# A change to a kernel

A Trainium2 kernel in raw Bass. Each change is traced through the code before it is run; then its result is given, and at the end why.

## The inputs

From the reference program:

~~~python
D_MODEL = 1024
BATCH = 1
SEQ = 512
DEPTH = 2
DEC_BATCH = 1
DEC_SEQ = 32
PAST_LEN = 256
CHUNK = 64
Q_BLOCK = 128
EPS = 1e-6
H_A = 8
A_NOPE = 64
A_ROPE = 32
A_V = 64
Q_LORA = 384
KV_LORA = 256
ROPE_THETA = 10000.0
H_B = 8
D_B = 64
H_C = 8
D_C = 64
H_IDX = 8
D_IDX = 64
TOPK_MAX = 256
NUM_BUCKETS = 32
MAX_DISTANCE = 256
N_BRANCH = 3
MIX_W = 512
D_FF = 2816
IN_SPLITS = (Q_LORA, KV_LORA, A_ROPE,
             H_B * D_B, H_B * D_B, H_B * D_B,
             H_C * D_C, D_C, D_C, H_IDX * D_IDX, D_IDX, H_IDX,
             D_MODEL, D_MODEL, D_MODEL)
IN_OFFSETS = tuple(int(o) for o in np.cumsum(IN_SPLITS)[:-1])
N_IN = int(sum(IN_SPLITS))
kernel_name = 'hybrid_mla_stickbreak_dsa_stream'
_drawn_inputs = setup_inputs
def setup_inputs(seed: int = 0) -> dict:
    key = jax.random.key(seed)
    ks = jax.random.split(key, 24)
    def nrm(k, shape, scale):
        return jax.random.normal(k, shape, jnp.float32) * scale
    def gain(k, shape):
        return 1.0 + 0.02 * jax.random.normal(k, shape, jnp.float32)
    return {
        'x_prompt': nrm(ks[0], (BATCH, SEQ, D_MODEL), 1.0),
        'x_sample': nrm(ks[1], (DEC_BATCH, DEC_SEQ, D_MODEL), 1.0),
        'cache_mla_ckv': nrm(ks[2], (DEPTH, DEC_BATCH, PAST_LEN, KV_LORA), 1.0),
        'cache_mla_krope': nrm(ks[3], (DEPTH, DEC_BATCH, PAST_LEN, A_ROPE), 1.0),
        'cache_sb_k': nrm(ks[4], (DEPTH, DEC_BATCH, PAST_LEN, H_B, D_B), 1.0),
        'cache_sb_v': nrm(ks[5], (DEPTH, DEC_BATCH, PAST_LEN, H_B, D_B), 1.0),
        'cache_dsa_k': nrm(ks[6], (DEPTH, DEC_BATCH, PAST_LEN, D_C), 1.0),
        'cache_dsa_v': nrm(ks[7], (DEPTH, DEC_BATCH, PAST_LEN, D_C), 1.0),
        'cache_dsa_kidx': nrm(ks[8], (DEPTH, DEC_BATCH, PAST_LEN, D_IDX), 1.0),
        'rel_bias': nrm(ks[9], (NUM_BUCKETS, H_C), 0.3),
        'ffn_pre_gain': gain(ks[10], (DEPTH, 2, D_MODEL)),
        'w_ffn_up': nrm(ks[11], (DEPTH, 2, D_MODEL, 2 * D_FF), D_MODEL ** -0.5),
        'w_ffn_down': nrm(ks[12], (DEPTH, 2, D_FF, D_MODEL), D_FF ** -0.5),
        'ffn_post_gain': gain(ks[13], (DEPTH, 2, D_MODEL)),
        'mix_pre_gain': gain(ks[14], (DEPTH, D_MODEL)),
        'w_in': nrm(ks[15], (DEPTH, D_MODEL, N_IN), D_MODEL ** -0.5),
        'mla_q_norm': gain(ks[16], (DEPTH, Q_LORA)),
        'w_mla_uq': nrm(ks[17], (DEPTH, Q_LORA, H_A * (A_NOPE + A_ROPE)), Q_LORA ** -0.5),
        'mla_kv_norm': gain(ks[18], (DEPTH, KV_LORA)),
        'w_mla_ukv': nrm(ks[19], (DEPTH, KV_LORA, H_A * (A_NOPE + A_V)), KV_LORA ** -0.5),
        'w_branch': nrm(ks[20], (DEPTH, N_BRANCH, MIX_W, D_MODEL), MIX_W ** -0.5),
        'w_o': nrm(ks[21], (DEPTH, D_MODEL, D_MODEL), D_MODEL ** -0.5),
        'mix_post_gain': gain(ks[22], (DEPTH, D_MODEL)),
    }
def setup_inputs(seed=0):
    import zlib
    import numpy as np
    out = dict(_drawn_inputs(seed))
    spreads = {}
    factors = {'mla_q_norm': 6.367, 'mla_kv_norm': 2.973}
    for name, (base, spread) in spreads.items():
        noise = np.random.default_rng([zlib.crc32(name.encode()), seed]).standard_normal(out[name].shape)
        drawn = base * np.exp(spread * noise) if base else spread * noise
        out[name] = __import__('jax').numpy.asarray(drawn.astype(out[name].dtype))
    for name, factor in factors.items():
        out[name] = (out[name] * factor).astype(out[name].dtype)
    return out
~~~

## The kernel

This version passes the check below. Parts that the changes do not touch are left out, as marked.

~~~python
import math
from contextlib import ExitStack
import numpy as np
import concourse.bass as bass
from concourse import mybir
F32 = mybir.dt.float32
F32R = mybir.dt.float32r
BF16 = mybir.dt.bfloat16
ALU = mybir.AluOpType
ACT = mybir.ActivationFunctionType
AX_X = mybir.AxisListType.X
P = 128
# ... lines 13 to 19 left out
NBLK = SEQ // QB
# ... lines 21 to 58 left out
N_HP = 4
N_BP = N_HP * NBLK
N_BU = N_BP + 3
# ... lines 62 to 91 left out
def build(nc, d):
    with ExitStack() as ctx:
# ... lines 94 to 119 left out
        arena = sb("arena", [P, ARENA])
# ... lines 121 to 185 left out
        S = {n: sem(n) for n in (
# ... lines 187 to 189 left out
            "sb_sp_ready", "sb_cum", "sb_later", "sb_a_ready", "sb_pv", "sb_out", "s_done", "bias_ready", "probs_ready",
# ... lines 191 to 205 left out
        def soft_plus(u):
            if u >= N_BP:
                return sb_s[:, :, 512 + P * (u - N_BP):512 + P * (u - N_BP) + P]
# ... lines 209 to 212 left out
        def stick_weights(u):
            i = u % 4
            at = P * (i * (i + 1) // 2)
            return sb_a[:, :, at:at + P * (i + 1)] if u < N_BP else sb_a[:, :, P * (u - N_BP):P * (u - N_BP) + P]
# ... lines 217 to 423 left out
        def _(pe):
# ... lines 425 to 697 left out
            def branch_b(l):
                nb, npv = l * N_BU, l * (N_BP + 1)
                rows = (NEW, P, P)
                def scores(u):
                    bank = pair_bank(u)
                    pe.wait_ge(S["sb_a_ready"], nb + u + 1)
                    if u < N_BP:
# ... lines 705 to 713 left out
                    else:
                        kt = 2 - (u - N_BP)
                        m, k0 = rows[u - N_BP], SEQ + P * kt
# ... lines 717 to 726 left out
                def cumulate(u):
                    bank = pair_bank(u)
                    pe.wait_ge(S["sb_sp_ready"], nb + u + 1)
                    if u < N_BP:
                        i = u % 4
                        w = P * (i + 1)
                        if i >= 2:
                            pe.wait_ge(S["sb_later"], l * 2 * N_HP + 2 * (u // 4) + i - 1)
# ... lines 735 to 738 left out
                    else:
                        m = rows[u - N_BP]
                        alone(pe)
                        for e in range(2):
                            for v in range(N_BP, u):
                                m2 = rows[v - N_BP]
# ... lines 745 to 762 left out
                for v in range(N_BU + 3):
# ... lines 764 to 767 left out
                    if 0 <= v - 3 < N_BP:
# ... lines 769 to 772 left out
                for h in range(H):
                    r = 64 * (h % 2)
                    for u in (N_BU - 1, N_BU - 2, N_BU - 3):
                        m, kt = rows[u - N_BP], 2 - (u - N_BP)
                        ins = mm(PS[r:r + 64, 4, 32 * (h // 2):32 * (h // 2) + 32], VB[0:m, 4 + kt, DH * h:DH * h + DH],
                                 stick_weights(u)[0:m, h % 2, 32 * (h // 2):32 * (h // 2) + 32],
                                 start=u == N_BU - 1, stop=u == N_BP, skip_group_check=True)
# ... lines 780 to 883 left out
        def _(act):
# ... lines 885 to 1089 left out
            def branch_b(l):
                nb, st, npv = l * N_BU, l * 2 * N_BU, l * (N_BP + 1)
# ... lines 1092 to 1094 left out
                def extent(u):
                    return (P, P * (u % 4 + 1)) if u < N_BP else (rows[u - N_BP], P)
# ... lines 1097 to 1107 left out
                def weights(u):
                    m, w = extent(u)
                    act.wait_ge(S["sb_cum"], nb + u + 1)
                    if u >= 4:
                        act.wait_ge(S["sb_pv"], npv + (u - 3 if u < N_BP else N_BP - 2) + 1)
# ... lines 1113 to 1123 left out
                act.wait_ge(S["sb_pv"], npv + N_BP + 2)
# ... lines 1125 to 1178 left out
        def _(dve):
# ... lines 1180 to 1229 left out
                    V.scalar_tensor_tensor(out=xT[:, k, :], in0=y[:, k, :], scalar=0.5 if half else 1.0, in1=xT[:, k, :],
                                           op0=ALU.mult, op1=ALU.add).then_inc(S["xnew"], 1)
                scale(0)
                scale(1)
                add(0)
                add(1)
                if then:
                    dve.wait_ge(S["xnew"], 8 + l * 24 + n_y * 8 + 1)
                    then(0)
                for k in range(2, KD):
                    scale(k)
                    if then:
                        dve.wait_ge(S["xnew"], 8 + l * 24 + n_y * 8 + k)
                        then(k - 1)
                    add(k)
                if then:
                    dve.wait_ge(S["xnew"], 8 + l * 24 + n_y * 8 + KD)
                    then(KD - 1)
            def filled(l, u, turn):
                dve.wait_ge(done[u], l * T_LAYER + turn + 1)
            def ffn(l, t0, pre, post, n_y, then):
                q = l * 2 + n_y // 2
                invert(l, pre)
                halves = lambda v: v.rearrange("p (a b) -> p a b", a=2)
                def gated(f, j):
                    g, up = gate_s[:, j, :], unit(1)[:, :, 0:HALF]
                    filled(l, 0, t0 + f)
                    dve.wait_ge(vacated[1], l * T_LAYER + t0 + f + 1)
                    V.tensor_tensor(halves(g), unit(0)[:, :, 0:HALF], halves(rstd[:]), ALU.mult).then_inc(vacated[0], 1)
                    dve.wait_ge(S["silu_done"], q * KF + f + 1)
                    V.tensor_tensor(g, g, rstd[:], ALU.mult).then_inc(S["gate_step"], 1)
                    hi = act_h[:, bass.ds(f, 1)].rearrange("p o n -> p (o n)")
                    lo = act_l[:, bass.ds(f, 1)].rearrange("p o n -> p (o n)")
                    filled(l, 1, t0 + f)
                    dve.wait_ge(S["gate_step"], q * 3 * KF + f * 3 + 1)
                    V.tensor_tensor(halves(hi), halves(g), up, ALU.mult).then_inc(S["gate_step"], 1)
                    V.tensor_tensor(halves(g), halves(g), up, ALU.mult).then_inc(S["gate_step"], 1)
                    dve.wait_ge(S["gate_step"], q * 3 * KF + f * 3 + 3)
                    V.tensor_tensor(lo, g, hi.bitcast(F32), ALU.subtract).then_inc(vacated[1], 1)
                alone(dve)
                with dve.Fori(0, KF // 2) as i:
                    gated(i * 2, 0)
                    gated(i * 2 + 1, 1)
                post_norm(l, post, y_f, True, n_y, then)
            def mixer(l):
                pre_norm(l, "mix", 1, u_norm_m, u_lm)
                for dst, src in ((ident_r, ident), (sb_mask_r, sb_mask), (chunk_mask_r, chunk_mask)):
                    V.tensor_copy(dst[:], src).then_inc(S["masks_ready"], 1)
                i = 0
                for s in range(1, 5):
                    w = MASK_W[s]
                    a = acc[:, ACC_AT[s]:ACC_AT[s] + w]
                    for h in range(H):
                        dve.wait_ge(S["idx_rel"], l * 32 + i + 3)
                        if h == 0:
                            V.tensor_scalar(a, rel[:, i % 2, 0:w], wI[:, s, h:h + 1], None, ALU.mult).then_inc(S["idx_acc"], 1)
                        else:
                            dve.wait_ge(S["idx_acc"], l * 32 + i + 2)
                            V.scalar_tensor_tensor(out=a, in0=rel[:, i % 2, 0:w], scalar=wI[:, s, h:h + 1], in1=a, op0=ALU.mult,
                                                   op1=ALU.add).then_inc(S["idx_acc"], 1)
                        i += 1
                dve.wait_ge(S["idx_acc"], l * 32 + 34)
                for s in range(1, 4):
                    w = MASK_W[s]
                    ins = V.memset(acc[0:CHUNK, ACC_AT[s] + w - CHUNK:ACC_AT[s] + w], LOWEST)
                link(l, ins)
                link(l, V.memset(msk[:, 0:P], 0.0))
                link(l, V.memset(msk[0:CHUNK, CHUNK:P], -BIG))
                select(l, 1, 1)
                select(l, 2, 2)
                rotate_keys(l)
                invert(l, "q")
                for k in range(KQ):
                    V.scalar_tensor_tensor(out=ql[:, k, :], in0=ql[:, k, :], scalar=g_of(l, 24 + k), in1=rstd[:],
                                           op0=ALU.mult, op1=ALU.mult).then_inc(S["lat_ready"], 1)
                invert(l, "kv", rstd_kv)
                for k in range(KKV):
                    for a, b, c in ((0, SEQ, 0), (KEY_NEW, NKEY, SEQ)):
                        V.scalar_tensor_tensor(out=ckv[:, k, a:b], in0=ckv[:, k, a:b], scalar=g_of(l, 27 + k),
                                               in1=rstd_kv[:, c:c + b - a], op0=ALU.mult, op1=ALU.mult).then_inc(S["lat_ready"], 1)
# ... lines 1310 to 1316 stand in the diff
                    for e, (name, dst) in enumerate(((f"qr{g}", qAr[:, g, :]), (f"qs{g}", rope_t))):
                        u = TILE[name] % 2
                        filled(l, u, turn_of(name))
                        V.tensor_tensor(a2(dst), unit(u)[:, :, 0:HALF], a2(ropes[:, e, :]), ALU.mult).then_inc(vacated[u], 1)
                    for name in (f"qr{g}", f"qs{g}"):
                        dve.wait_ge(vacated[TILE[name] % 2], l * T_LAYER + turn_of(name) + 3)
                    V.tensor_tensor(qAr[:, g, :], qAr[:, g, :], rope_t, ALU.add).then_inc(S["qr_ready"], 1)
                    dve.wait_ge(S["qr_ready"], l * 2 + g + 1)
                attend(l, 0)
                attend(l, 1)
                dve.wait_ge(S["branch_out"], l * N_PAIR + N_PAIR + 2)
                V.tensor_copy(o_h[2][:], qC).then_inc(S["split_c"], 1)
                dve.wait_ge(S["split_c"], l * 2 + 1)
                V.tensor_tensor(o_l[2][:], qC, o_h[2][:].bitcast(F32), ALU.subtract).then_inc(S["split_c"], 1)
                for m in range(2 * KD, N_MERGE):
                    merge(l, m)
                post_norm(l, "mix_post", y_m, False, 1, lambda k: split_input(l, "pre_b", 2, k))
            def merge(l, m):
                halves = lambda v: v.rearrange("p (a b) -> p a b", a=2)
                ph, n = m // KD, m % KD
                if m == 0:
                    dve.wait_ge(S["x_saved"], 16 * (l + 1))
                dve.wait_ge(S["gate_out"], l * N_MERGE + m + 2)
                dve.wait_ge(S["br_done"], l * N_MERGE + m + 1)
                V.scalar_tensor_tensor(out=halves(merged[:, n, :] if ph == 0 else mt), in0=halves(gate_t), scalar=1.0,
                                       in1=unit(3 if ph < 2 else 1)[:, :, 0:HALF], op0=ALU.add, op1=ALU.mult).then_inc(S["br_out"], 1)
                if ph == 0:
                    return
                dve.wait_ge(S["br_out"], l * N_MERGE + m + 2)
                if ph == 1:
                    V.tensor_tensor(merged[:, n, :], merged[:, n, :], mt, ALU.add).then_inc(S["merge_step"], 1)
                    dve.wait_ge(S["merge_step"], l * 3 * KD + n + 1)
                    return
                V.tensor_tensor(merged_h[:, n, :], merged[:, n, :], mt, ALU.add).then_inc(S["merge_step"], 1)
                V.tensor_tensor(mt, merged[:, n, :], mt, ALU.add).then_inc(S["merge_step"], 1)
                dve.wait_ge(S["merge_step"], l * 3 * KD + KD + 2 * n + 2)
                V.tensor_tensor(merged_l[:, n, :], mt, merged_h[:, n, :].bitcast(F32), ALU.subtract).then_inc(S["merge_ready"], 1)
                dve.wait_ge(S["merge_ready"], l * KD + n + 1)
            def select_round(l, s, r):
                w, k = MASK_W[s], (TOPK if s < 4 else TOPK_S)
                src = acc[:, ACC_AT[s]:ACC_AT[s] + w] if r == 0 else topw[:, 0:w]
                link(l, V.max(m8[:], src))
                if r < k // 8 - 1:
                    link(l, V.match_replace(topw[:, 0:w], m8[:], src, LOWEST))
            def select(l, s, n):
                for r in range((TOPK if s < 4 else TOPK_S) // 8):
                    select_round(l, s, r)
                select_last(l, s, n)
            def select_last(l, s, n):
                w, k = MASK_W[s], (TOPK if s < 4 else TOPK_S)
                a = acc[:, ACC_AT[s]:ACC_AT[s] + w]
                wk, eq, cu = topw[:, 0:w], eqv[:, 0:w], cum[:, 0:w]
                link(l, V.tensor_scalar(wk, a, m8[:, 7:8], None, ALU.is_gt))
                link(l, V.tensor_reduce(cnt[:, 0:1], wk, AX_X, ALU.add))
                link(l, V.tensor_scalar(cnt[:, 1:2], cnt[:, 0:1], -1.0, float(k), ALU.mult, ALU.add))
                link(l, V.tensor_scalar(eq, a, m8[:, 7:8], None, ALU.is_equal))
                link(l, V.tensor_tensor_scan(cu, eq, eq, 0.0, ALU.add, ALU.max))
                link(l, V.scalar_tensor_tensor(out=cu, in0=cu, scalar=cnt[:, 1:2], in1=eq, op0=ALU.is_le, op1=ALU.mult))
                link(l, V.tensor_tensor(wk, wk, cu, ALU.add))
                V.tensor_scalar(msk[:, MASK_AT[s]:MASK_AT[s] + w], wk, -1.0, BIG, ALU.add, ALU.mult).then_inc(S["sel_ready"], 1)
                dve.wait_ge(S["sel_ready"], l * 4 + n)
                alone(dve)
            def rotate_keys(l):
                dve.wait_ge(S["ropes_in"], 16)
                for name in ("kr", "krs"):
                    dve.wait_ge(vacated[TILE[name] % 2], l * T_LAYER + turn_of(name) + 3)
                link(l, V.tensor_tensor(kr_raw[:, 1, :], kr_raw[:, 1, :], ropes[:, 1, :], ALU.mult))
                V.tensor_tensor(rope_t, kr_raw[:, 0, :], ropes[:, 0, :], ALU.mult).then_inc(S["rope_step"], 1)
                dve.wait_ge(S["rope_step"], l * 3 + 1)
                for a, b, c in ((0, SEQ, 0), (KEY_NEW, NKEY, SEQ)):
                    V.tensor_tensor(kr[:, a:b], rope_t[:, c:c + b - a], kr_raw[:, 1, c:c + b - a], ALU.add).then_inc(S["rope_step"], 1)
                dve.wait_ge(S["rope_step"], l * 3 + 3)
            def branch_b(l):
                nb = l * N_BU
                rows = (NEW, P, P)
                for at in (0, 896):
                    ins = V.memset(sb_s[:, :, at:at + P], 0.0)
                link(l, ins)
                for u in range(N_BU):
                    m, w = (P, P * (u % 4 + 1)) if u < N_BP else (rows[u - N_BP], P)
                    dve.wait_ge(S["sb_soft"], nb + u + 1)
                    if u >= 3:
                        dve.wait_ge(S["sb_cum"], nb + (u - 2 if u < N_BP else N_BP - 1))
                    V.scalar_tensor_tensor(out=soft_plus(u)[0:m], in0=PS[0:m, pair_bank(u):pair_bank(u) + 2, 0:w], scalar=0.0,
                                           in1=sb_e[u % 2][0:m, :, 0:w], op0=ALU.max, op1=ALU.add).then_inc(S["sb_sp_ready"], 1)
                    if u < N_BP and u % 4 in (1, 2):
                        before = sb_s[:, :, 0:256] if u % 4 == 1 else sb_s[:, :, 896:1280]
                        n = l * 2 * N_HP + 2 * (u // 4) + u % 4
                        dve.wait_ge(S["sb_sp_ready"], nb + u + 1)
# ... lines 1406 to 1413 stand in the diff
                def bias(i):
                    p, s, e = UNITS[i]
                    w = keys(s)[1]
                    x = PS[:, score_bank(c, i), 0:w]
                    dve.wait_ge(S["s_done"], n0 + i + 1)
                    dve.wait_ge(S["probs_ready"], n0 + i + 2)
                    if c == 1:
                        h = 2 * p + e
                        if s == 0:
                            if h < 4:
                                dve.wait_ge(S["t5_in01"], (l * 4 + 4) * 16)
                            else:
                                dve.wait_ge(S[f"t5_in{h // 2}"], (l * 2 + 2) * 16)
                        if s == 4 and e == 0:
                            dve.wait_ge(S["t5s_in"], (l * 8 + 8) * 16)
                        t5 = T5[:, h % 4, 384 - P * s:384 - P * s + w] if s < 4 else T5s[:, e, :]
                        dve.wait_ge(S["pt_done"], n0 + i + 1)
                        x = probs(c, i)[:, 0:w]
                        link(l, V.scalar_tensor_tensor(out=x, in0=PS[:, score_bank(c, i), 0:w], scalar=SCALE_C, in1=t5, op0=ALU.mult,
                                                       op1=ALU.add))
                        link(l, V.tensor_tensor(x, x, msk[:, MASK_AT[s]:MASK_AT[s] + w], ALU.add))
                    link(l, V.tensor_reduce(mx[:, i % 2:i % 2 + 1], x, AX_X, ALU.max))
                    V.tensor_scalar(nbias[:, i % 2:i % 2 + 1], mx[:, i % 2:i % 2 + 1], -SCALE_A if c == 0 else -1.0, None,
                                    ALU.mult).then_inc(S["bias_ready"], 1)
                def normalise(p, i):
                    q = 5 * c + p
                    n = 8 if p < 4 else 2
                    dve.wait_ge(S["pv_done"], n0 + i + 3)
                    dve.wait_ge(S["probs_ready"], n0 + i + 4)
                    dve.wait_ge(S["ot_done"], q0 + p + 1)
                    link(l, V.reciprocal(rinv[:, q % 2, 0:n], sums[:, q % 2, 0:n]))
                    V.tensor_tensor(OT[:, q % 2, 0:n * DH].rearrange("p (a b) -> p a b", a=n),
                                    PS[:, 4, 0:n * DH].rearrange("p (a b) -> p a b", a=n),
                                    rinv[:, q % 2, 0:n].unsqueeze(2).broadcast_to([P, n, DH]), ALU.mult).then_inc(S["heads_normed"], 1)
                n = len(UNITS)
                ends = {7: 0, 15: 1, 23: 2, 31: 3, 33: 4}
                for i in range(n + 4):
                    if i and FILL[i - 1][2] == 72:
                        merge(l, KD * c + FILL[i - 1][0])
                    if i < n:
                        bias(i)
                    if c == 0 and 2 <= i <= n + 1:
# ... lines 1456 to 1461 stand in the diff
            for l in range(DEPTH):
                count[0] = 0
                ffn(l, T_A, "pre_a", "post_a", 0, None)
                mixer(l)
                ffn(l, T_B, "pre_b", "post_b", 2, (lambda k: split_input(l + 1, "pre_a", 0, k)) if l + 1 < DEPTH else None)
                assert count[0] == per, count[0]
DVE_STEPS = (1 + 1 + 2 + sum(2 * (k // 8) - 1 + 7 for k in (TOPK, TOPK, TOPK, TOPK_S)) + 1
             + len(UNITS) * (1 + 3) + N_PAIR)
def t5_buckets():
    rel = np.arange(NREL) - (SEQ - 1)
    nb, max_exact = 16, 8
    n = np.abs(rel)
    large = max_exact + (np.log(np.maximum(n, 1).astype(np.float32) / np.float32(max_exact)) / np.float32(math.log(256 / max_exact))
                         * np.float32(nb - max_exact)).astype(np.int32)
    return np.where(rel > 0, nb, 0) + np.where(n < max_exact, n, np.minimum(large, nb - 1))
def shape_constants():
    onehot = np.zeros((32, NREL), np.float32)
    onehot[t5_buckets(), np.arange(NREL)] = 1
    k, q = np.arange(P)[:, None], np.arange(P)[None, :]
    cst = np.zeros((P, 6, P), np.float32)
    cst[:, 0] = 1
    cst[:, 1] = -1
    cst[:, 2] = np.where(k >= q, -1, 0)
    cst[:, 3] = np.eye(P)
    cst[:, 4] = np.where(k >= q, -BIG, 0)
    cst[:, 5] = np.where((k < CHUNK) & (q >= CHUNK), -BIG, 0)
    pos = np.concatenate([np.arange(SEQ), PAST + np.arange(NEW)]).astype(np.float32)
    half = ROPE // 2
    inv = np.float32(10000.0) ** (-np.arange(half, dtype=np.float32) / np.float32(half))
    ang = pos[None, :] * inv[:, None]
    c, s = np.cos(ang), np.sin(ang)
    ropes = np.stack([np.tile(np.concatenate([c, c]), (4, 1)), np.tile(np.concatenate([-s, s]), (4, 1))], axis=1)
    return onehot, cst, np.ascontiguousarray(ropes.astype(np.float32))
def kernel(**inputs):
    from concourse import bacc as _bacc
    from concourse.bass_utils import run_bass_kernel_spmd as _run
    a = {k: np.asarray(v) for k, v in inputs.items()}
    L = DEPTH
    onehot, cst, ropes = shape_constants()
    at = np.concatenate([[0], np.cumsum([384, 256, 32, 512, 512, 512, 512, 64, 64, 512, 64, 8, 1024, 1024, 1024])])
    part = {n: np.arange(at[i], at[i + 1]) for i, n in enumerate(
        ["ql", "kv", "kr", "qb", "kb", "vb", "qc", "kc", "vc", "qi", "ki", "wi", "ga", "gb", "gc"])}
    swap = np.concatenate([np.arange(16, 32), np.arange(16)])
    krs = part["kr"][swap]
    cols = np.concatenate([part["ki"], part["ki"], part["qi"], part["kc"], part["kc"], part["qc"],
                           part["kr"], part["kr"], part["kr"], part["kr"], krs, krs, krs, krs, part["ql"], part["kv"],
                           part["qb"], part["kb"], part["kv"][:128]])
    w_in = a["w_in"].reshape(L, KD, P, -1)
    def tiles(w, n):
        k = w.shape[1]
        return w.reshape(L, k, P, n, P).transpose(0, 3, 2, 1, 4).reshape(L, n, P, k * P)
    def groups(w, g):
        n, f = w.shape[1], w.shape[3]
        return w.reshape(L, n // g, g, P, f).transpose(0, 1, 3, 2, 4).reshape(L, n // g, P, g * f)
    uq = a["w_mla_uq"].reshape(L, KQ, P, H * 96)
    h = np.arange(H)[:, None]
    nope = (h * 96 + np.arange(64)).reshape(-1)
    rp = h * 96 + 64 + np.arange(32)
    rs = h * 96 + 64 + swap
    uq_cols = np.concatenate([nope, rp[:4].reshape(-1), rs[:4].reshape(-1), rp[4:].reshape(-1), rs[4:].reshape(-1)])
    ukv = a["w_mla_ukv"].reshape(L, KKV, P, H * 128)
    un = (h * 128 + np.arange(64)).reshape(-1)
    uv = (h * 128 + 64 + np.arange(64)).reshape(-1)
    gates = np.stack([tiles(w_in[..., part[g]], KD) for g in ("ga", "gb", "gc")], axis=2)
    br = a["w_branch"].reshape(L, 3, 4, P, KD, P).transpose(0, 4, 1, 3, 2, 5).reshape(L, KD, 3, P, 4 * P)
    vcwi = np.concatenate([part["vc"], part["wi"]])
    def gcols(g):
        return g.reshape(L, -1, P).transpose(2, 0, 1)
    def feat(x):
        return x.reshape(L, PAST, -1).transpose(0, 2, 1)
    def tokm(x):
        return x.reshape(L, 2, P, -1).transpose(0, 2, 1, 3)
    f = a["ffn_pre_gain"]
    g = a["ffn_post_gain"]
    arrays = {
        "x": np.concatenate([a["x_prompt"][0], a["x_sample"][0]]).T.reshape(KD, P, TOK).transpose(1, 0, 2),
        "cst": cst, "ropes": ropes, "onehot": onehot, "rel_bias": a["rel_bias"],
        "gains": np.concatenate([gcols(v) for v in (f[:, 0], g[:, 0], a["mix_pre_gain"], a["mla_q_norm"], a["mla_kv_norm"],
                                                    a["mix_post_gain"], f[:, 1], g[:, 1])], axis=2),
        "w_up": a["w_ffn_up"].reshape(L, 2, KD, P, 2, KF, P).transpose(0, 1, 5, 3, 4, 2, 6).reshape(L, 2 * KF, P, 2048),
# ... lines 1542 to 1582 left out
~~~

## The check

Each version is built for the chip and then run in the instruction-level simulator with its race detector on. The run must end, and the outputs must be finite and agree with the reference within bounds. A version can fail by a data race, a semaphore race, a deadlock, NaN or inf, wrong values, a read of memory that it has not written, or a refusal by the build. The simulator fills memory that was never written with NaN and refuses most reads of bytes that still belong to an earlier tile.

## Change 1, to the kernel above

~~~diff
--- before.py
+++ after.py
@@ -1310,7 +1310,6 @@
                 select(l, 4, 3)
                 dve.wait_ge(S["rows_ki"], 16 * (l * 2 + 2))
                 branch_b(l)
-                select_last(l, 3, 4)
                 dve.wait_ge(S["rows_out"], 16 * (l * 12 + 12))
                 for g in range(2):
                     a2 = lambda v: v.rearrange("p (a b) -> p a b", a=2)
@@ -1406,8 +1405,6 @@
                         if u % 4 == 2:
                             dve.wait_ge(S["sb_later"], n - 1)
                         V.tensor_tensor(later_keys(u % 4 + 1), soft_plus(u), before, ALU.add).then_inc(S["sb_later"], 1)
-                    if u < N_BP:
-                        select_round(l, 3, u)
                 dve.wait_ge(S["sb_out"], l * 5 + 5)
             def attend(l, c):
                 n0, q0 = l * N_UNIT + c * 34, l * N_PAIR + 5 * c
@@ -1456,6 +1453,10 @@
                         copy_probs(dve, V.tensor_copy, n0, i - 2)
                     if i - 3 in ends:
                         normalise(ends[i - 3], i - 3)
+                    if c == 0 and 2 <= i < 18:
+                        select_round(l, 3, i - 2)
+                    if c == 0 and i == 18:
+                        select_last(l, 3, 4)
                 merge(l, KD * c + KD - 1)
             for k in range(KD):
                 split_input(0, "pre_a", 0, k)
~~~

### Trace

1. Hunk 1 removes `select_last(l, 3, 4)` between `branch_b(l)` and the `rows_out` wait. It touches acc, topw, eqv, cum, cnt, m8, msk for row tile 3, the link semaphore and `sel_ready`. Hunk 2 removes `select_round(l, 3, u)` for u < N_BP in branch_b; it touches acc, topw, m8 and the link semaphore. Hunk 3 adds `select_round(l, 3, i - 2)` for c == 0 and 2 <= i < 18, and `select_last(l, 3, 4)` at i == 18.

2. Round count. N_BP = N_HP * NBLK = 4 * 4 = 16. The old calls gave r = 0 to 15; the new ones give i = 2 → r = 0, i = 9 → r = 7, i = 17 → r = 15. The bound is `k // 8 - 1`; a 128-entry selection has 16 rounds, matching the passing code's 16. Round 15 therefore makes no `match_replace`, as before. Units number 34 (`ends` reaches 33, and `n0` steps by 34), so i runs 0 to 37 and reaches 18.

3. Chain between rounds. Is anything writing m8 or topw between r and r + 1? Between them the DVE runs merge, bias, copy_probs and normalise. Their printed targets are mx, nbias, rinv, OT, merged, mt, merged_h, merged_l and probs. None names topw or m8. The last `V.max` at i = 17 leaves m8 for `m8[:, 7:8]` at i = 18. By name the chain survives; addresses inside the arena are in left-out lines.

4. Same-engine ordering. The Trainium skill, on VectorE, says a DRAIN does not make a read after write safe without a semaphore. Each new selection instruction goes through `link(l, ...)`, whose body is left out; the final one uses `sel_ready` with its own wait. Neighbouring bias steps use link too, and bias ends with an increment of `bias_ready` whose output the selection does not read.

5. Link count. Does `assert count[0] == per` still hold? Removed per layer: 16 max, 15 match_replace and 7 in select_last. Added: the same 38. DVE_STEPS has `2 * (k // 8) - 1 + 7` per tile, and its sum is unchanged. Positions in the sequence shift, but each printed link call takes its value as it is issued. The c == 0 guard prevents a second selection.

6. `sel_ready` values. The calls are select(1,1), select(2,2), select(4,3), then select_last(3,4). The fourth increment is still last, giving l*4 + 4, and `dve.wait_ge(S["sel_ready"], l * 4 + n)` is met by its own increment. No second writer appears.

7. Consumer of the mask. When is msk for s = 3 first read? `link(l, V.tensor_tensor(x, x, msk[...], ALU.add))` stands under `if c == 1`. attend(l, 1) comes after attend(l, 0), so i = 18 of c = 0 precedes every such read. In c = 0, x is PS directly and no msk is used.

8. A cycle through another queue. Would an engine wait for `sel_ready` l*4 + 4 before feeding c = 0? The DVE now needs `s_done`, `probs_ready`, `gate_out`, `br_done` and `pv_done` for early units before it posts that value. If ACT, PE or a load queue waited for it before that work, all would stop. The deciding lines are left out. No printed wait outside the DVE names `sel_ready`, so no cycle can be drawn.

9. Overlap of storage. acc tile 3, topw, eqv and cum now stay live through unit 18 of c = 0, beside qAr, rope_t, probs, OT, merged and mt. rope_t is written after branch_b, where acc was formerly dead. In `rotate_keys` the same rope_t was already written while acc tile 3 was live, before its rounds, so rope_t cannot cover acc tile 3. topw and rope_t no longer overlap in lifetime, since the first topw write follows the qAr add. For probs, OT, qAr and merged the placement is left out.

10. Waits removed. The deleted calls carried link waits and the `sel_ready` wait only. The waits for `sb_soft`, `sb_cum`, `sb_sp_ready`, `sb_later` and `sb_out` all stay. The first acc read still follows the idx_acc waits and the memsets of LOWEST. No PSUM bank is touched by the moved code.

11. The selection is complete once, in order, before its sole printed reader. The riskiest new access is acc tile 3 and topw during c = 0; rope_t is closed by rotate_keys, other aliases and cross-queue waits are not printed. The printed lines forecast a pass, with a deadlock on `sel_ready` or a race through the arena as the remaining risk.

Verdict before the run: it passes the check (chance of passing: 56 in 100).

### Result

The version failed with a data race.

~~~text
RaceCondition: Single-core race (core 0)
WRITE(arena) without proper synchronization with prior op READ(arena) which is DVE instruction #342, but this WRITE is only synchronized with DVE instructions through #341.
Prior Instruction I-20875 : DVE TensorTensor wait:S[sb_later]>=7 out=[dt.float32@arena_set+18832:[[32328, 128], [1664, 2], [1, 384]]] in=[dt.float32@arena_set+18064:[[32328, 128], [1664, 2], [1, 384]], dt.float32@arena_set+18448:[[32328, 128], [1664, 2], [1, 384]]] op=AluOpType.add  update:S[sb_later]++1
Current Instruction I-20881 : DVE TensorScalarPtr wait:S[sb_cum]>=15 out=[dt.float32@arena_set+18064:[[32328, 32], [1664, 2], [1, 128]]] in=[dt.float32@PS_set+1024:[[4096, 32], [512, 2], [1, 128]], 0, dt.float32@sq_set:[[1088, 32], [544, 2], [1, 128]]] op0=AluOpType.max reverse0=False op1=AluOpType.add reverse1=False apply_transpose=False is_tensor_scalar_addr=False is_scalar_tensor_tensor=True is_tensor_tensor_scan=False negate_second_output=False  update:S[sb_sp_ready]++1
~~~

## Trying a fix

The message sets DVE's write of soft_plus(16) against its own earlier read of the same bytes. 18064 is sb_s column 512: soft_plus(14), read at u = 14 by the later_keys add (#342, the eighth sb_later increment), and also the start of soft_plus(16). The u = 14 wait on sb_sp_ready covers only #341. At u = 16 the wait sb_cum >= 15 covers cumulate(14), which needs sb_later 7; only cumulate(15) needs 8. Hunk 2 removed select_round from branch_b, whose link calls likely gave that order. The repair must make DVE wait for its eighth increment before u = 16; this also covers columns 640 to 895, written at u = 17 and 18. A direct wait needs no further PE progress. Earlier adds are covered by sb_later, later sb_sp_ready waits or cumulate(4g + 3).

~~~diff
--- before.py
+++ after.py
@@ -1397,4 +1397,6 @@
                     if u >= 3:
                         dve.wait_ge(S["sb_cum"], nb + (u - 2 if u < N_BP else N_BP - 1))
+                    if u == N_BP:
+                        dve.wait_ge(S["sb_later"], 2 * N_HP * (l + 1))
                     V.scalar_tensor_tensor(out=soft_plus(u)[0:m], in0=PS[0:m, pair_bank(u):pair_bank(u) + 2, 0:w], scalar=0.0,
                                            in1=sb_e[u % 2][0:m, :, 0:w], op0=ALU.max, op1=ALU.add).then_inc(S["sb_sp_ready"], 1)
~~~

Four groups add two increments each, so sb_later reaches 8 in layer 0 and 16 in layer 1 before u = 16. The wait is for DVE's own issued work, so it cannot deadlock, and the next increments follow it. No link count changes. The run stopped before attend, so an alias of topw, eqv, cum or row tile 3 of acc with attention storage may still show. That unprinted placement is the main risk. Chance of passing: 56 in 100.

The patched version passed the check.

The pass bears out that the missing order lay before u = 16 and that the moved selection fits the simulator's checks; the patched version was not run on a chip. The patch supplies that order with a real wait and keeps the whole move. The "must" of the try is too strong: a wait for `sb_cum` at nb + 16 would order the write too, since `cumulate(15)` waits for the eighth add. The wait could also stand right after the u = 14 add. What `link` waited for stays a guess, its body being left out.

## Why change 1 failed

A buffer that a DVE instruction has read may be rewritten, by an instruction that does not itself read it, only after a wait that proves that reader complete, by the reader's own increment or by one that is ordered after it, or after an explicit drain; the checker asks for this even within one engine, as the message shows. Before the change, linked selection instructions after each add likely gave that order.

Likely only the checker objects: the queue is FIFO and the u = 15 instruction lies between. The Trainium skill's VectorE page reports stale data for a read after a write with no semaphore between, and that one intervening instruction removed it; here a write follows a read.

The trace in hindsight. Step 10 fell short. Its list of what the deleted calls carried omits `alone(dve)`, which `select_last` also calls and whose body is left out, and the surviving waits were merely listed. It assumed that the removed waits ordered only the selection's own buffers, and no step recounted the buffer reuse in `branch_b`. The printed lines sufficed to see that the waits on `sb_sp_ready` and `sb_later` before the write at u = 16 do not include the last add. What the waits on `sb_soft` and `sb_cum` imply rests on left-out lines; the message shows that they do not include that add either. The place of `soft_plus(14)` is in left-out lines, so the printed code makes the overlap only a suspicion, which the message confirms. Step 11 then named acc tile 3 and topw as the riskiest access, while the race lay between two accesses that the diff had not moved.

Step 9 is also loose: topw and rope_t "no longer overlap" suggests that they did. By the printed order rope_t was finished in `rotate_keys` before the rounds and rewritten after `select_last`. Neither the deadlock on `sel_ready` feared in steps 8 and 11 nor a race from the new lifetimes occurred in the patched version, which keeps the move.

To carry over. When instructions that carry waits are moved out of a loop, recount for each buffer reused in that loop which remaining wait proves its last reader or writer complete, the tail trips after the regular ones included.
